# A change to a kernel

A Trainium2 kernel in raw Bass for eight cores. Each change is traced through the code before it is run; then its result is given, and at the end why.

## The inputs

From the reference program:

~~~python
D_MODEL = 2048
BATCH = 8
SEQ = 2048
DEPTH = 1
MIX_WIDTH = D_MODEL
POOL_WIDTH = D_MODEL // 2
POOL_WINDOWS = (2, 4, 8, 16)
POOL_GROUP = POOL_WIDTH // len(POOL_WINDOWS)
RET_WIDTH = MIX_WIDTH - POOL_WIDTH
RET_HEADS = 4
RET_HEAD_DIM = RET_WIDTH // RET_HEADS
RET_CHUNK = 128
ROPE_BASE = 10000.0
D_FF = -(-8 * D_MODEL // (3 * 256)) * 256
IN_WIDTH = POOL_WIDTH + 4 * RET_WIDTH
N_MOD = 6
EPS = 1e-6
kernel_name = 'hybrid_pool_retention_encoder_block'
def setup_inputs(seed: int = 0) -> dict:
    key = jax.random.key(seed)
    ks = jax.random.split(key, 20)
    f32 = jnp.float32
    L = DEPTH
    def nrm(k, shape, fan_in):
        return jax.random.normal(k, shape, f32) * (fan_in ** -0.5)
    base = np.log(-np.log(1.0 - 2.0 ** (-5.0 - np.arange(RET_HEADS)))).astype(np.float32)
    return {
        'x': jax.random.normal(ks[0], (BATCH, SEQ, D_MODEL), f32),
        'c': jax.random.normal(ks[1], (BATCH, D_MODEL), f32),
        'w_ada': nrm(ks[2], (L, D_MODEL, N_MOD * D_MODEL), D_MODEL),
        'b_ada': 0.02 * jax.random.normal(ks[3], (L, N_MOD * D_MODEL), f32),
        'norm1_g': 1.0 + 0.02 * jax.random.normal(ks[4], (L, D_MODEL), f32),
        'w_in': nrm(ks[5], (L, D_MODEL, IN_WIDTH), D_MODEL),
        'pool_w': nrm(ks[6], (L, len(POOL_WINDOWS), POOL_GROUP, POOL_GROUP), POOL_GROUP),
        'pool_scale': 1.0 + 0.02 * jax.random.normal(ks[7], (L, POOL_WIDTH), f32),
        'ret_decay_fwd': jnp.asarray(base)[None, :] + 0.05 * jax.random.normal(ks[8], (L, RET_HEADS), f32),
        'ret_decay_bwd': jnp.asarray(base)[None, :] + 0.05 * jax.random.normal(ks[9], (L, RET_HEADS), f32),
        'w_out': nrm(ks[10], (L, MIX_WIDTH, D_MODEL), MIX_WIDTH),
        'norm2_g': 1.0 + 0.02 * jax.random.normal(ks[11], (L, D_MODEL), f32),
        'w_gate': nrm(ks[12], (L, D_MODEL, D_FF), D_MODEL),
        'w_up': nrm(ks[13], (L, D_MODEL, D_FF), D_MODEL),
        'w_down': nrm(ks[14], (L, D_FF, D_MODEL), D_FF),
        'final_g': 1.0 + 0.02 * jax.random.normal(ks[15], (D_MODEL,), f32),
    }
~~~

## The kernel

This version passes the check below. Parts that the changes do not touch are left out, as marked.

~~~python
import numpy as np
import concourse.bass as bass
import concourse.mybir as mybir
from concourse.bass_utils import run_bass_kernel_spmd
F32 = mybir.dt.float32
BF16 = mybir.dt.bfloat16
U8 = mybir.dt.uint8
ALU = mybir.AluOpType
AF = mybir.ActivationFunctionType
AX = mybir.AxisListType
S = 2048
D = 2048
KC = 16
DFF = 5632
NFC = 44
NCH = 16
NH = 4
DH = 256
EPS = 1e-6
NCORES = 8
NDS = 6
NJP = NFC // 2
LN16 = -2.772588722239781
class Tally:
    def __init__(self, nc):
        self.nc = nc
        self.handle = {}
        self.count = {}
        self.value = {}
        self.final = False
    def sem(self, name):
        if name not in self.handle:
            self.handle[name] = self.nc.alloc_semaphore(name)
        return self.handle[name]
    def done(self, name, *event, by=1):
        h = self.sem(name)
        self.count[name] = self.count.get(name, 0) + by
        if event:
            if self.final:
                assert self.value[event] == (name, self.count[name]), event
            else:
                assert event not in self.value, event
                self.value[event] = (name, self.count[name])
        return h, by
    def landed(self, name, *event):
        return self.done(name, *event, by=16)
    def at(self, *event):
        if not self.final:
            return None, 1
        name, v = self.value[event]
        return self.handle[name], v
class Waits:
    def __init__(self, e):
        self.e = e
        self.top = {}
    def wait_ge(self, sem, v):
        if self.top.get(id(sem), 0) < v:
            self.top[id(sem)] = v
            self.e.wait_ge(sem, v)
class Count:
    def wait_ge(self, *a, **k):
        return self
    then_inc = matmul = transpose = activation = tensor_copy = tensor_tensor = tensor_scalar = wait_ge
    scalar_tensor_tensor = reciprocal = reduce_sum = memset = dma_start = wait_ge
class Arena:
    def __init__(self, nc, nbytes):
        self.t = nc.alloc_sbuf_tensor("arena", [128, nbytes], U8)
        self.n = nbytes
        self.off = 0
    def take(self, n):
        o = self.off
        self.off += (n + 63) // 64 * 64
        assert self.off <= self.n, f"SBUF arena overflow {self.off}>{self.n}"
        return o
    def at(self, off, shape, dtype, parts=128):
        esz = 2 if dtype == BF16 else 4
        ne = int(np.prod(shape))
        assert off + ne * esz <= self.n
        ap = self.t[0:parts, off:off + ne * esz].bitcast(dtype)
        if len(shape) == 2:
            ap = ap.rearrange("p (a b) -> p a b", b=shape[1])
        elif len(shape) == 3:
            ap = ap.rearrange("p (a b c) -> p a b c", b=shape[1], c=shape[2])
        return ap
    def alloc(self, shape, dtype, parts=128):
        esz = 2 if dtype == BF16 else 4
        return self.at(self.take(int(np.prod(shape)) * esz), shape, dtype, parts)
def v256(ap):
    return ap.rearrange("p (a b) -> p a b", b=256)
def v512(ap):
    return ap.rearrange("p (a b) -> p a b", b=512)
WIN_ORDER = [("p", 3), ("p", 2), ("p", 1), ("p", 0)] + [(c, h) for h in range(NH) for c in ("k", "v", "q", "g")]
WIN_BASE = {"p": 0, "q": 1024, "k": 2048, "v": 3072, "g": 4096}
WIN_SLOT = ["W0", "W1", "A0", "W1", "A0", "W0", "W1", "A0", "W0", "W1", "A0", "W0", "W1", "A0", "W0", "W1", "A0", "W0", "W1", "A0"]
SHIFT_SLOT = ["W2", "A1", "KVa", "KVb", "W2", "A1", "KVa", "W2"]
LANES = [(v, col) for v in (3, 4, 2) for col in range(KC)]
WO_ORDER = (0, 1, 3, 2, 4, 5, 6, 7)
GU_SEQ = [(0, 0), (0, 2), (0, 3), (1, 0), (1, 2), (1, 3), (0, 1), (1, 1)] + [(jp, tt) for jp in range(2, NJP) for tt in range(4)]
class Plan:
# ... lines 100 to 128 left out
    def add(self, *step):
        self.steps.append(step)
    def bank(self, b, *emptied_by):
        prior, self.freed[b] = self.freed[b], emptied_by
        return prior
    def stat(self, *used_by):
        s_ = self.nstat % 16
        self.nstat += 1
        prior, self.stat_used[s_] = self.stat_used.get(s_), used_by
        return s_, prior
    def grp(self, key, tile):
        g = self.ngrp
        self.ngrp += 1
        self.slab_end[key] = ("grp", g)
        self.tile_end[tile] = ("grp", g)
        return g, g % 3, self.bank(g % 3, "ev", g)
    def mod_slab(self, v, cb, bank):
        self.add("mod", v, cb, bank, self.bank(bank, "modT", v) if cb == 0 else None)
    def ada_load(self):
        if self.nada < 8:
            self.add("adaload", self.nada)
            self.nada += 1
    def lane_load(self):
        if self.nlane < len(LANES):
            self.add("laneload", self.nlane)
            self.nlane += 1
    def mod_jobs(self):
        for cb in range(8):
            self.mod_slab(0, cb, 3)
            if cb != 3:
                self.ada_load()
            yield
        for i in range(len(LANES)):
            self.add("laneA", i)
            yield
            self.add("laneB", i)
            self.lane_load()
            yield
    def mod_step(self):
        if self.nmod < 8 + 2 * len(LANES):
            next(self.jobs)
            self.nmod += 1
    def xload(self, m):
        self.add("xload", m)
    def norm(self, m):
        self.add("nrm", m, *self.stat("xn", m))
    def xtr(self, m):
        if m < NCH:
            self.add("xtr", m, self.bank(4, "hT", m, 0), self.bank(5, "hT", m, 1))
    def norm_ahead(self, m):
        if m < NCH:
            self.norm(m)
            if m + 4 < NCH:
                self.xload(m + 4)
    def prefetch(self, upto):
        while self.nwin < min(upto, len(WIN_ORDER)):
            self.add("winload", self.nwin)
            self.nwin += 1
    def pool_group(self, gi, fc, tt):
        g, b, fr = self.grp(("p", gi), tt)
        self.grp_of["p", gi, fc, tt] = g
        self.add("pgrp", gi, fc, tt, g, b, fr)
    def pool_win(self, gi, fc):
        for part in range(max(1, gi) if gi != 1 else 2):
            self.add("pwin", gi, fc, part)
            yield
    def pool_lin(self, gi):
        for tt in range(4):
            k = self.nstg
            self.nstg += 1
            bk = [4 + (2 * (k + 1) + dc) % 4 for dc in range(2)]
            self.add("plin", gi, tt, k, bk, [self.bank(bk[dc], "plev", gi, tt, dc) for dc in range(2)])
            yield
    def tables(self):
        self.add("tab0")
        for h in range(NH):
            for item in range(5):
                self.add("tab", h, item)
                yield
# ... lines 208 to 230 left out
        after = {0: (4,), 1: (5,), 2: (6, 7)}
# ... lines 232 to 258 left out
        def stream_a():
            yield from self.pool_win(3, 1)
            yield from self.pool_lin(3)
            self.add("pwload", 1)
            yield from self.pool_win(2, 0)
            yield from self.pool_win(2, 1)
            yield from self.pool_lin(2)
            self.add("pwload", 0)
        sa_ = stream_a()
        order = [(1, fc, tt) for fc in range(2) for tt in range(4)] + [(0, fc, tt) for tt in range(4) for fc in range(2)]
        for i, (gi, fc, tt) in enumerate(order):
# ... lines 270 to 291 left out
        for tt in range(4):
# ... lines 293 to 296 left out
    def cs_load(self):
        if self.ncs < 8 * NH:
            self.add("csload", self.ncs)
        self.ncs += 1
    def rope(self, c, h):
        for tt in range(4):
            i = self.nrope
            self.nrope += 1
            self.rope_of[i] = (c, h, tt)
            self.add("ropeA", c, h, tt, i, *self.grp((c, h), tt))
            yield
            self.add("ropeB", c, h, tt, i, *self.grp((c, h), tt))
            self.cs_load()
            yield
    def vals(self, h):
        for n2 in range(NCH // 2):
            g = self.grp(("v", h), n2 // 2)
            self.v_grp[h, n2] = g[0]
            self.add("vgrp", h, n2, *g)
            yield
    def gates(self, h):
        for tt in range(4):
            for fc in range(2):
                g = self.grp(("g", h), tt)
                self.g_grp[h, tt] = g[0]
                self.add("ggrp", h, tt, fc, *g)
                yield
    def flush(self):
        while self.late:
            self.add(*self.late.pop(0))
    def k_tr(self, h, ns_, dirn):
        j = (ns_[0] // 2) % 2
        self.add("ktr", h, ns_, dirn, self.bank(7, "kdt", h, dirn, ns_[-1]), self.kdt_used.get(j))
        for n in ns_:
            self.cast_of[h, dirn, n, "kdt"] = ("kdt", h, dirn, ns_[-1])
    def k_delta(self, h, n, dirn, first, bank):
        i = self.ns32
        self.ns32 += 1
        self.s32_of[i] = (h, dirn, n)
        self.add("kdelta", h, n, dirn, first, bank, i, self.cast_of[h, dirn, n, "kdt"], self.bank(bank, "S", i))
        self.kdt_used[(n // 2) % 2] = ("kdmm", h, dirn, n)
        self.late.append(("kcast", h, n, dirn, i))
    def bchain(self, h):
        prev = None
        for pr in [(14, 15), (12, 13), (10, 11), (8, 9), (6, 7), (4, 5), (2, 3), (1,), None]:
            if prev is not None:
                for q_, n in enumerate(sorted(prev, reverse=True)):
                    self.k_delta(h, n, "b", n == NCH - 1, 6 - q_)
            if pr is not None:
                self.k_tr(h, pr, "b")
                prev = pr
            else:
                self.k_tr(h, (0, 1), "f")
            yield
# ... lines 351 to 399 left out
        def stream_b():
            for gi in (1, 0):
                yield from self.pool_win(gi, 0)
                yield from self.pool_win(gi, 1)
                for _ in range(2):
                    yield
                yield from self.pool_lin(gi)
        def both(a, b):
            for g in (a, b):
                for _ in g:
                    yield
# ... lines 411 to 432 left out
        def out_round():
            if not self.live:
                return
            self.flush()
            if next(self.ocons, "end") == "end":
                self.live = False
# ... lines 439 to 484 left out
    def norm2_b(self, m, half, b, direct):
        self.direct[m] = direct
        self.add("n2tr", m, half, b, direct, self.bank(b, "h2e", m, half))
    def ring_load(self, kind, key):
        k = len(self.ring)
        self.ring.append(key)
        self.add("ringload", k, kind, key)
        return k
# ... lines 493 to 496 left out
        def lanes():
            for cb in range(8):
                k = self.ring_load("ada", ("ada5", cb))
                for t_ in range(2):
                    self.add("glane", 2 * cb + t_, k, t_)
                    self.ring_end[k] = ("modT", 5, 2 * cb + t_)
                    yield
        gl = lanes()
        loaded = {0: None}
        for q_, (jp, tt) in enumerate(GU_SEQ):
# ... lines 507 to 534 left out
                    self.add("bcast", 5, [(0, self.bank(0, "bc", 5, 0)), (4, self.bank(4, "bc", 5, 1)),
                                          (0, self.bank(0, "bc", 5, 2)), (4, self.bank(4, "bc", 5, 3))])
                if jq == 1:
                    self.add("fgload")
        assert ndown == 4 * NDS
        self.act_at = {(tt, jp): q_ for q_, (jp, tt) in enumerate(GU_SEQ)}
    def down(self):
        self.add("xoload", 0)
        for tt in range(4):
            if tt < 3:
                for g_ in range(NDS):
                    self.add("chload", tt + 1, g_, None)
            for db in range(4):
                bo = 4 - 4 * (db % 2)
                last = tt == 3 and db == 3
                fr = [self.bank(bo + m, "dne", tt, db, m) for m in range(4)]
                if last:
                    for jg in range(NDS):
                        self.add("lastload", jg)
                    for m in range(4):
                        self.add("dnlast", m, bo, fr[m])
                        self.add("fin", tt, db, m, bo)
                        self.add("finm", tt, m, *self.stat("fo", tt, m))
                else:
                    for jg in range(NDS):
                        k = self.ring_load("down", ("down", db, jg, tt))
                        self.ring_end[k] = ("dnmm", tt, db, jg)
                        self.add("dn", tt, db, jg, k, bo, fr if jg == 0 else None)
                    for m in range(4):
                        self.add("fin", tt, db, m, bo)
            if tt < 3:
                for m in range(4):
                    self.add("finm", tt, m, *self.stat("fo", tt, m))
                self.add("xoload", tt + 1)
def build_nc():
    nc = bass.Bass("TRN2", target_bir_lowering=False)
    def din(name, shape, dt=F32):
        return nc.dram_tensor(name, shape, dt, kind="ExternalInput").ap()
    x = din("x", [S, D])
    cT = din("cT", [128, KC])
    crow = din("crow", [D])
    w_ada = din("w_ada", [48, 128, 4096])
    b_ada = din("b_ada", [128, 6 * KC])
    g1n = din("g1n", [128, KC])
    g2n = din("g2n", [128, KC])
    fgr = din("fg", [D])
    w_in = din("w_in", [20, 128, 4096])
    pool_w = din("pool_w", [4, 256, 256])
    pscale = din("pscale", [128, 8])
    decay = din("decay", [128, 8])
    w_out = din("w_out", [8, 128, 4096])
    w_gate = din("w_gate", [22, 128, 4096])
    w_up = din("w_up", [22, 128, 4096])
    w_down = din("w_down", [4, 128, NFC * 512])
    cs = din("cs", [4, 128, 1024])
    cmat = din("cmat", [128, 514])
    edge = din("edge", [128, 64])
    identf = din("identf", [128, 128])
    out = nc.dram_tensor("out", [S, D], F32, kind="ExternalOutput").ap()
    catT = nc.dram_tensor("catT", [8, 128, KC - 2, 256], BF16).ap()
    wsc = nc.dram_tensor("wsc", [4 * NDS, 128, 4096], BF16).ap()
    x1d = nc.dram_tensor("x1d", [S, D], F32).ap()
    h2d = nc.dram_tensor("h2d", [NCH, 128, KC * 128], BF16).ap()
    actd = nc.dram_tensor("actd", [4, 128, NFC * 512], BF16).ap()
    ar = Arena(nc, 207 * 1024)
    PS = [nc.alloc_psum_tensor(f"ps{i}", [128, 512], F32) for i in range(8)]
    PSB = [p[:, :].bitcast(BF16) for p in PS]
# ... lines 602 to 635 left out
    L = S + 16
    LB = (L * 4 + 63) // 64 * 64
# ... lines 638 to 691 left out
    fg_bc = ar.at(o_hT + 7 * 8192, (D,), F32)
# ... lines 693 to 697 left out
    xo = [ar.at(o_, (D,), F32) for o_ in (o_x1, o_x1 + 8192, o_x1 + 16384, o_KV0)]
    junk5 = ar.at(o_X + 12288, (512,), BF16)
    plan = Plan()
    T = Tally(nc)
    done, landed, at = T.done, T.landed, T.at
    g_last = plan.slab_end["g", NH - 1]
    def st(s_, i):
        return stat[:, 4 * s_ + i:4 * s_ + i + 1]
    def nslab(jg):
        return min(8, NFC - jg * 8)
    def gu_slab(which, ld):
        return v256(pre[which] if ld is None else wo[ld[which] % 5])
    def tensor(e):
        w = Waits(e)
        def group(key, g, b, fr, fc, tt):
            if fr:
                w.wait_ge(*at(*fr))
            w.wait_ge(*at("win", *key))
            sl = v256(slab[WIN_SLOT[WIN_ORDER.index(key)]])
            for kc in range(KC):
                ins = e.matmul(PS[b][:, :], lhsT=sl[:, kc, fc * 128:(fc + 1) * 128], rhs=hT[tt][:, kc, :],
                               start=(kc == 0), stop=(kc == KC - 1))
            ins.then_inc(*done("pe", "grp", g))
        def shifted(tt):
            w.wait_ge(*at("sh", tt, 14))
            w.wait_ge(*at("sh", tt, 15))
# ... lines 724 to 915 left out
    def scalar(e):
        w = Waits(e)
        for kind, *a in plan.steps:
# ... lines 919 to 936 left out
            elif kind == "pgrp":
# ... lines 938 to 941 left out
                u = (3 - gi) % 2 * 2 + fc
                e.activation(out=upad[u][:, 8 + tt * 512:8 + (tt + 1) * 512], in_=PS[b][:, :], func=AF.Copy).then_inc(*done("act", "ev", g))
            elif kind == "plin":
                gi, tt, k, bk, _ = a
# ... lines 946 to 948 left out
                for dc in range(2):
                    w.wait_ge(*at("plmm", gi, tt, dc))
                    col = gi * 2 + dc
                    e.activation(out=stg[k % 2][:, :, dc, :], in_=PS[bk[dc]][:, :].rearrange("p (a b) -> p a b", b=256),
                                 func=AF.Copy, scale=psc_sb[:, col:col + 1]).then_inc(*done("act", "plev", gi, tt, dc))
            elif kind == "tab0":
                w.wait_ge(*at("dec"))
                e.activation(out=lg, in_=dec_sb, func=AF.Exp).then_inc(*done("act", "lg0"))
                w.wait_ge(*at("lg"))
                e.activation(out=cdec, in_=lg, func=AF.Exp, scale=128.0).then_inc(*done("act", "cdec"))
            elif kind == "tab":
                h, item = a
# ... lines 961 to 966 left out
                else:
                    o, i_ = kd[:, 4 * (item - 3) + h:4 * (item - 3) + h + 1], tm[:, 0:1]
                e.activation(out=o, in_=i_, func=AF.Exp).then_inc(*done("act", "tab", h, item))
            elif kind == "cact":
                w.wait_ge(*at("cin"))
                w.wait_ge(*at("modmm", 0, 7))
                e.activation(out=c_bc, in_=c_in, func=AF.Silu).then_inc(*done("act", "cbc"))
            elif kind == "shift":
                t, = a
                w.wait_ge(*at("modT", 0))
                w.wait_ge(*at(*plan.pool_tile_end[t]))
                for kc in range(2, KC, 3):
                    e.activation(out=hT[t][:, kc, :], in_=hT[t][:, kc, :], func=AF.Identity, bias=b1[:, kc:kc + 1]).then_inc(*done("act", "sh", t, kc))
            elif kind == "vgrp":
                h, n2, g, b, _ = a
# ... lines 982 to 986 left out
                e.activation(out=vtok[h % 2][:, n2 * 2:n2 * 2 + 2, :], in_=PS[b][:, :].rearrange("p (a b) -> p a b", b=256),
                             func=AF.Copy).then_inc(*done("act", "ev", g))
            elif kind == "ggrp":
                h, tt, fc, g, b, _ = a
# ... lines 991 to 993 left out
                else:
                    w.wait_ge(*at("ot", h - 1, NCH - 1))
                e.activation(out=sgT[:, fc, tt * 512:(tt + 1) * 512], in_=PS[b][:, :], func=AF.Silu).then_inc(*done("act", "ev", g))
            elif kind == "ktr":
                h, ns_, dirn, _, used = a
# ... lines 999 to 1006 left out
                e.activation(out=kdt2[(ns_[0] // 2) % 2][:, c0:c1], in_=PSB[7][:, c0:c1], func=AF.Copy,
                             scale=kd[:, col:col + 1]).then_inc(*done("act", "kdt", h, dirn, ns_[-1]))
            elif kind == "kcast":
                h, n, dirn, i = a
# ... lines 1011 to 1017 left out
                else:
                    if h > 0:
                        w.wait_ge(*at("omm", h - 1, n - 1))
                    o = Sb_all[:, n - 1, :]
                e.activation(out=o, in_=S32[i % 2], func=AF.Copy).then_inc(*done("act", "cast", h, dirn, n))
            elif kind == "outmm":
                h, n, s_, prior, _ = a
# ... lines 1025 to 1029 left out
                elif h > 0:
                    w.wait_ge(*at("otr", h - 1, NCH - 2 + n))
                e.activation(out=retn[n % 2], in_=PS[5][:, 0:256], func=AF.Square, accum_out=st(s_, 0)).then_inc(*done("act", "oss", h, n))
                w.wait_ge(*at("oss", h, n))
                e.activation(out=st(s_, 1), in_=st(s_, 0), func=AF.Sqrt, scale=1.0 / DH, bias=epsb).then_inc(*done("act", "osd", h, n))
            elif kind == "outnorm":
                h, n, s_ = a
                w.wait_ge(*at("ors", h, n))
                e.activation(out=retn[n % 2], in_=PS[5][:, 0:256], func=AF.Copy, scale=st(s_, 2)).then_inc(*done("act", "retn", h, n))
            elif kind == "bcast":
                v, banks = a
                w.wait_ge(*at(*g_last))
                for q_, (b, _) in enumerate(banks):
                    w.wait_ge(*at("bcmm", v, q_))
                    e.activation(out=g1_bc[:, q_ * 512:(q_ + 1) * 512], in_=PS[b][:, :], func=AF.Copy).then_inc(*done("act", "bc", v, q_))
            elif kind == "n2":
                m, s_, prior = a
# ... lines 1047 to 1049 left out
                w.wait_ge(*at("modT", *LANES[-1]))
                e.activation(out=junk, in_=x1[m % 3], func=AF.Square, accum_out=st(s_, 0)).then_inc(*done("act", "n2ss", m))
                w.wait_ge(*at("n2ss", m))
                e.activation(out=st(s_, 1), in_=st(s_, 0), func=AF.Sqrt, scale=1.0 / D, bias=epsb).then_inc(*done("act", "n2sd", m))
            elif kind == "n2tr":
                m, half, b, direct, _ = a
# ... lines 1056 to 1063 left out
                        o = (h2T[m // 4][:, m % 4] if direct else h2m)[:, kc, :]
                        ins = e.activation(out=o, in_=PSB[b][:, kc * 128:(kc + 1) * 128], func=AF.Identity, scale=a2[:, kc:kc + 1], bias=b2[:, kc:kc + 1])
                        if kc < 7:
                            ins.then_inc(*done("act"))
                        else:
                            ins.then_inc(*done("act", "h2e", m, 0))
            elif kind == "cact4":
                w.wait_ge(*at("cin4"))
                e.activation(out=c_bc, in_=c_in4, func=AF.Silu).then_inc(*done("act", "cbc4"))
            elif kind == "gu":
                q_, jp, tt, ld, sl = a
                for jj in range(2):
                    w.wait_ge(*at("gumm", q_, jj, 0))
                    if q_ > 0:
                        w.wait_ge(*at("am", q_ - 1, jj))
                    else:
                        w.wait_ge(*at("xn2", NCH - 2))
                        w.wait_ge(*at("x1st", NCH - 2))
                    e.activation(out=sgt[jj], in_=PS[sl[jj][0]][:, :], func=AF.Silu).then_inc(*done("act", "sg", q_, jj))
            elif kind == "fin":
                tt, db, m, bo = a
                w.wait_ge(*at("xof", tt, db, m))
                if tt or db or m:
                    w.wait_ge(*at("fss", *divmod(((tt * 4 + db) * 4 + m - 1) // 4, 4), (m - 1) % 4))
                e.activation(out=junk5, in_=xo[m][:, db * 512:(db + 1) * 512], func=AF.Square,
                             accum_out=ssq[:, m * 4 + db:m * 4 + db + 1]).then_inc(*done("act", "fss", tt, db, m))
            elif kind == "finm":
                tt, m, s_, prior = a
                w.wait_ge(*at("fsum", tt, m))
                e.activation(out=st(s_, 1), in_=st(s_, 0), func=AF.Sqrt, scale=1.0 / D, bias=epsb).then_inc(*done("act", "fsd", tt, m))
    def vector(e):
        w = Waits(e)
        def lane_half(fl, i, half):
            sl = slice(half * 1024, half * 1024 + 1024)
            return e.scalar_tensor_tensor(out=fl[:, sl], in0=fl[:, sl], scalar=1.0, in1=c_bc[:, sl], op0=ALU.mult, op1=ALU.mult,
                                          accum_out=macc[:, i % 2, half:half + 1])
        def lane_sum(v, col, i):
            return e.scalar_tensor_tensor(out=modT[:, v, col:col + 1], in0=macc[:, i % 2, 0:1], scalar=macc[:, i % 2, 1:2],
                                          in1=bT[:, v, col:col + 1], op0=ALU.add, op1=ALU.add)
        def pool_part(gi, fc, part):
            up = upad[(3 - gi) % 2 * 2 + fc]
            buf = (sa, sb)
            if part == 0:
                for tt in range(4):
                    w.wait_ge(*at("ev", plan.grp_of["p", gi, fc, tt]))
                if gi < 3 or fc > 0:
                    w.wait_ge(*at("pooled", *((gi, 0) if fc else (gi + 1, 1))))
                e.tensor_tensor(out=sa[:, 1:L], in0=up[:, 0:L - 1], in1=up[:, 1:L], op=ALU.add).then_inc(*done("dve", "win", gi, fc, 0))
            cur, lo = 0, 1
            for i, sh in enumerate((1, 2, 4)[:gi]):
                nlo = lo + sh
                hi = L - nlo
                if part == (1, 1, 2)[i]:
                    w.wait_ge(*at("win", gi, fc, i))
                    e.tensor_tensor(out=buf[1 - cur][:, nlo:hi], in0=buf[cur][:, nlo - sh:hi - sh], in1=buf[cur][:, nlo + sh:hi + sh],
                                    op=ALU.add).then_inc(*done("dve", "win", gi, fc, i + 1))
                cur, lo = 1 - cur, nlo
            if part == (0, 1, 1, 2)[gi]:
                cu, po = buf[cur], pooledT[:, fc, :]
                w.wait_ge(*at("win", gi, fc, gi))
                if gi < 3:
                    w.wait_ge(*at("plmm", gi + 1, 3, 1))
                e.scalar_tensor_tensor(out=po, in0=cu[:, 8:8 + S], scalar=1.0 / (2 << gi), in1=up[:, 8:8 + S],
                                       op0=ALU.mult, op1=ALU.subtract).then_inc(*done("dve", "pooled0", gi, fc))
                w.wait_ge(*at("edge"))
                for sd, c0 in ((0, 8), (1, S)):
                    ev = etmp[:, sd * 8:sd * 8 + 8]
                    e.tensor_tensor(out=ev, in0=cu[:, c0:c0 + 8], in1=edge_sb[:, gi, sd, :], op=ALU.mult).then_inc(*done("dve", "edged", gi, fc, sd))
                    w.wait_ge(*at("edged", gi, fc, sd))
                    e.tensor_tensor(out=po[:, c0 - 8:c0], in0=ev, in1=up[:, c0:c0 + 8],
                                    op=ALU.subtract).then_inc(*(done("dve", "pooled", gi, fc) if sd else done("dve")))
        for kind, *a in plan.steps:
# ... lines 1136 to 1145 left out
            elif kind == "nrm":
                m, s_, _ = a
                w.wait_ge(*at("xsd", m))
                e.reciprocal(out=st(s_, 2), in_=st(s_, 1)).then_inc(*done("dve", "xrs", m))
                w.wait_ge(*at("xrs", m))
                if m >= 3:
                    w.wait_ge(*at("xT", m - 3, 1))
                e.tensor_scalar(out=xh[m % 3], in0=xt[m % 4], scalar1=st(s_, 2), scalar2=None, op0=ALU.mult).then_inc(*done("dve", "xn", m))
            elif kind == "xtr":
                m = a[0]
# ... lines 1156 to 1159 left out
            elif kind == "a1":
                w.wait_ge(*at("modT", 1))
                w.wait_ge(*at("g1n"))
                e.scalar_tensor_tensor(out=a1, in0=modT[:, 1, :], scalar=1.0, in1=g1n_sb, op0=ALU.add, op1=ALU.mult).then_inc(*done("dve", "a1"))
            elif kind == "scale":
                t, = a
                w.wait_ge(*at("a1"))
                w.wait_ge(*at("hT", 4 * t + 3, 1))
                for kc in range(KC):
                    if kc % 3 != 2:
                        e.tensor_scalar(out=hT[t][:, kc, :], in0=hT[t][:, kc, :], scalar1=a1[:, kc:kc + 1], scalar2=None,
                                        op0=ALU.mult).then_inc(*done("dve", "sc", t, kc))
            elif kind == "pgrp":
                gi, fc, tt, g, b, _ = a
# ... lines 1174 to 1179 left out
            elif kind == "tab0":
                w.wait_ge(*at("lg0"))
                e.tensor_scalar(out=lg, in0=lg, scalar1=-1.0, scalar2=None, op0=ALU.mult).then_inc(*done("dve", "lg"))
            elif kind == "tab":
                h, item = a
# ... lines 1185 to 1191 left out
                if item == 0:
                    e.tensor_scalar(out=tm[:, 0:128], in0=cm[:, 0:128], scalar1=lf, scalar2=LN16, op0=ALU.mult, op1=ALU.add).then_inc(*done("dve", "taba", h))
                    w.wait_ge(*at("taba", h))
                    ins = e.scalar_tensor_tensor(out=tm[:, 0:128], in0=cm[:, 128:256], scalar=lb, in1=tm[:, 0:128], op0=ALU.mult, op1=ALU.add)
# ... lines 1196 to 1222 left out
            elif kind == "ropeA":
# ... lines 1224 to 1228 left out
                else:
                    w.wait_ge(*at("roped", *plan.rope_of[i - 1]))
                e.tensor_tensor(out=rt[0], in0=PS[b][:, :], in1=csb[i % 2][:, 0, :], op=ALU.mult).then_inc(*done("dve"))
                e.tensor_tensor(out=rt[1], in0=PS[b][:, :], in1=csb[i % 2][:, 1, :], op=ALU.mult).then_inc(*done("dve", "ev", g))
            elif kind == "ropeB":
                c, h, tt, i, g, b, _ = a
# ... lines 1235 to 1243 left out
                elif c == "q":
                    w.wait_ge(*at("smm", h - 1, NCH - 1))
                e.tensor_tensor(out=rt[2], in0=PS[b][:, :], in1=csb[i % 2][:, 1, :], op=ALU.mult).then_inc(*done("dve", "rope2", i))
                w.wait_ge(*at("rope2", i))
                e.tensor_tensor(out=dst[:, 0, sl], in0=rt[0], in1=rt[2], op=ALU.subtract).then_inc(*done("dve", "rope3", i))
                w.wait_ge(*at("rope3", i))
                e.tensor_tensor(out=rt[2], in0=PS[b][:, :], in1=csb[i % 2][:, 0, :], op=ALU.mult).then_inc(*done("dve", "ev", g))
                w.wait_ge(*at("ev", g))
                e.tensor_tensor(out=dst[:, 1, sl], in0=rt[1], in1=rt[2], op=ALU.add).then_inc(*done("dve", "roped", c, h, tt))
            elif kind == "kdelta":
# ... lines 1254 to 1259 left out
                else:
                    col = h if dirn == "f" else 4 + h
                    w.wait_ge(*at("S", i - 1))
                    e.scalar_tensor_tensor(out=S32[i % 2], in0=S32[(i - 1) % 2], scalar=cdec[:, col:col + 1], in1=PS[b][:, :],
                                           op0=ALU.mult, op1=ALU.add).then_inc(*done("dve", "S", i))
            elif kind == "scores":
                h, n, _ = a
# ... lines 1267 to 1272 left out
                w.wait_ge(*at("roped", "q", h, n // 4))
                e.tensor_tensor(out=PTm[n % 2], in0=PS[4][:, 0:128], in1=DmT[:, h, :], op=ALU.mult).then_inc(*done("dve", "PTm", h, n))
                e.tensor_tensor(out=qfb[n % 2], in0=qT[:, :, ns].unsqueeze(1).to_broadcast([128, 2, 2, 128]),
                                in1=rowfb[:, h].unsqueeze(2).to_broadcast([128, 2, 2, 128]), op=ALU.mult).then_inc(*done("dve", "qfb", h, n))
            elif kind == "outnorm":
                h, n, s_ = a
                w.wait_ge(*at("osd", h, n))
                e.reciprocal(out=st(s_, 2), in_=st(s_, 1)).then_inc(*done("dve", "ors", h, n))
            elif kind == "outtr":
                h, n, _ = a
                ns = slice(n * 128, (n + 1) * 128)
                w.wait_ge(*at("otr", h, n))
                w.wait_ge(*at("ev", plan.g_grp[h, n // 4]))
                r4 = (n // 2) % 3
                if h == NH - 1:
# ... lines 1288 to 1296 left out
                e.tensor_tensor(out=dst, in0=PSB[3][:, 0:256].rearrange("p (a b) -> p a b", b=128), in1=sgT[:, :, ns],
                                op=ALU.mult).then_inc(*done("dve", "ot", h, n))
            elif kind == "a2":
                w.wait_ge(*at("modT", 4, KC - 1))
                w.wait_ge(*at("g2n"))
                e.scalar_tensor_tensor(out=a2, in0=modT[:, 4, :], scalar=1.0, in1=g2n_sb, op0=ALU.add, op1=ALU.mult).then_inc(*done("dve", "a2"))
            elif kind == "wout":
                m, db, k, b, _ = a
# ... lines 1305 to 1308 left out
                if k >= 2:
                    w.wait_ge(*at("x1f", (k - 2) // 4, (k - 2) % 4))
                e.tensor_tensor(out=tmpA[k % 2], in0=PS[b][:, :], in1=g1_bc[:, ds_], op=ALU.mult).then_inc(*done("dve", "wo", m, db))
                w.wait_ge(*at("wo", m, db))
                e.tensor_tensor(out=x1[m % 3][:, ds_], in0=x1[m % 3][:, ds_], in1=tmpA[k % 2], op=ALU.add).then_inc(*done("dve", "x1f", m, db))
            elif kind == "n2late":
                m, s_ = a
                w.wait_ge(*at("n2sd", m))
                e.reciprocal(out=st(s_, 2), in_=st(s_, 1)).then_inc(*done("dve", "n2rs", m))
                w.wait_ge(*at("n2rs", m))
                if m >= 2:
                    w.wait_ge(*at("n2tr", m - 2, 1))
                else:
                    w.wait_ge(*at(*g_last))
                e.tensor_scalar(out=xh[m % 2], in0=x1[m % 3], scalar1=st(s_, 2), scalar2=None, op0=ALU.mult).then_inc(*done("dve", "xn2", m))
            elif kind == "n2tr":
                m, half, b, direct, _ = a
# ... lines 1326 to 1340 left out
            elif kind == "gu":
                q_, jp, tt, ld, sl = a
                ai = q_ % 6
                for jj in range(2):
# ... lines 1345 to 1348 left out
                    else:
                        w.wait_ge(*at("x1st", NCH - 1 if ai < 4 else NCH - 2))
                        w.wait_ge(*at("xn2", NCH - 1))
                    e.tensor_tensor(out=ast[ai][:, jj, :], in0=PS[sl[jj][0] + 1][:, :], in1=sgt[jj], op=ALU.mult).then_inc(*done("dve", "am", q_, jj))
            elif kind == "glane":
                i, k, t_ = a
# ... lines 1355 to 1357 left out
                if i >= 2:
                    w.wait_ge(*at("modT", 5, i - 2))
                for half in range(2):
                    lane_half(fl, i, half).then_inc(*done("dve", "glane", i, half))
                w.wait_ge(*at("glane", i, 1))
                lane_sum(5, i, i).then_inc(*done("dve", "modT", 5, i))
            elif kind == "fin":
                tt, db, m, bo = a
                ds_ = slice(db * 512, (db + 1) * 512)
                k = (tt * 4 + db) * 4 + m
                if tt == 3 and db == 3:
                    w.wait_ge(*at("dnlastmm", m))
                else:
                    w.wait_ge(*at("dnmm", tt, db, NDS - 1))
                w.wait_ge(*at("bc", 5, 3))
                w.wait_ge(*at("xo", tt, m))
                if k >= 2:
                    w.wait_ge(*at("xof", (k - 2) // 16, (k - 2) // 4 % 4, (k - 2) % 4))
                e.tensor_tensor(out=tmpA[k % 2], in0=PS[bo + m][:, :], in1=g2_bc[:, ds_], op=ALU.mult).then_inc(*done("dve", "dne", tt, db, m))
                w.wait_ge(*at("dne", tt, db, m))
                e.tensor_tensor(out=xo[m][:, ds_], in0=xo[m][:, ds_], in1=tmpA[k % 2], op=ALU.add).then_inc(*done("dve", "xof", tt, db, m))
            elif kind == "finm":
                tt, m, s_, prior = a
                w.wait_ge(*at("fss", tt, 3, m))
                w.wait_ge(*at(*prior))
                e.reduce_sum(out=st(s_, 0), in_=ssq[:, m * 4:m * 4 + 4], axis=AX.X).then_inc(*done("dve", "fsum", tt, m))
                w.wait_ge(*at("fsd", tt, m))
                e.reciprocal(out=st(s_, 2), in_=st(s_, 1)).then_inc(*done("dve", "frs", tt, m))
                w.wait_ge(*at("fg"))
                w.wait_ge(*at("frs", tt, m))
                e.scalar_tensor_tensor(out=xo[m], in0=xo[m], scalar=st(s_, 2), in1=fg_bc, op0=ALU.mult, op1=ALU.mult).then_inc(*done("dve", "fo", tt, m))
    def gpsimd(e):
        w = Waits(e)
        for kind, *a in plan.steps:
            if kind == "sc1load":
                cb, = a
                e.dma_start(out=SC1[cb], in_=w_ada[8 + cb]).then_inc(*landed(f"dt{cb}" if cb < 7 else "dW2", "ada", 1, cb))
            elif kind == "adaload":
                cb, = a
                n_ = SHIFT_SLOT[cb]
                if cb in (0, 4, 7):
                    w.wait_ge(*at("modmm", 1, 7) if cb == 0 else at("modmm", 0, 0 if cb == 4 else 4))
                elif cb == 1:
                    w.wait_ge(*at("xT", 14, 1))
                    w.wait_ge(*at("xsd", 15))
                elif cb == 5:
                    w.wait_ge(*at("modmm", 0, 1))
                elif cb == 6:
                    w.wait_ge(*at("modmm", 0, 2))
                else:
                    w.wait_ge(*at("xn", 12 if cb == 2 else 13))
                e.dma_start(out=slab[n_], in_=w_ada[cb]).then_inc(*landed("d" + n_, "ada", 0, cb))
            elif kind == "laneload":
                i, = a
                v, col = LANES[i]
                if i >= 3:
                    w.wait_ge(*at("lane1", i - 3))
                else:
                    w.wait_ge(*at("modmm", 0, 7))
                e.dma_start(out=lane[i % 3], in_=w_ada[v * 8 + col // 2][:, (col % 2) * 2048:(col % 2) * 2048 + 2048]).then_inc(*landed(f"dln{i % 3}", "lane", i))
            elif kind == "winload":
# ... lines 1419 to 1483 left out
    def sync(e):
        w = Waits(e)
        for kind, *a in plan.steps:
# ... lines 1487 to 1571 left out
            elif kind == "fgload":
                w.wait_ge(*at("womm", NCH - 1, 3))
                e.dma_start(out=fg_bc, in_=fgr.partition_broadcast(128)).then_inc(*landed("dfg", "fg"))
            elif kind == "gu":
                q_, jp, tt, _, _ = a
                w.wait_ge(*at("am", q_, 1))
                e.dma_start(out=actd[tt][:, jp * 1024:(jp + 1) * 1024], in_=ast[q_ % 6].rearrange("p a b -> p (a b)")).then_inc(*landed(f"dast{q_ % 6}", "act", q_))
            elif kind == "chload":
                tt, g_, q_ = a
                s_ = tt % 2
                n = nslab(g_) * 512
                if q_ is not None:
                    w.wait_ge(*at("gumm", q_, 1, 1))
                elif tt == 1:
                    w.wait_ge(*at("gumm", len(GU_SEQ) - 1, 1, 1))
                else:
                    w.wait_ge(*at("dnmm", tt - 2, 3, g_))
                for jp in range(4 * g_, min(4 * g_ + 4, NJP)):
                    w.wait_ge(*at("act", plan.act_at[tt, jp]))
                e.dma_start(out=chunk[s_][g_][:, 0:n], in_=actd[tt][:, g_ * 4096:g_ * 4096 + n]).then_inc(*landed(f"dch{s_}{g_}", "ch", tt, g_))
            elif kind == "xoload":
                tt, = a
                for m in range(4):
                    r0 = (tt * 4 + m) * 128
                    if tt == 0:
                        for q_ in range(len(GU_SEQ) - 6, len(GU_SEQ)):
                            w.wait_ge(*at("act", q_))
                        w.wait_ge(*at("gumm", len(GU_SEQ) - 1, 1, 1))
                    else:
                        w.wait_ge(*at("out", tt - 1, m))
                    w.wait_ge(*at("x1st", tt * 4 + m))
                    e.dma_start(out=xo[m], in_=x1d[r0:r0 + 128, :]).then_inc(*landed(f"dxo{m}", "xo", tt, m))
            elif kind == "finm":
                tt, m = a[0], a[1]
                r0 = (tt * 4 + m) * 128
                w.wait_ge(*at("fo", tt, m))
                e.dma_start(out=out[r0:r0 + 128, :], in_=xo[m]).then_inc(*landed(f"dout{m}", "out", tt, m))
        for m in range(4):
            w.wait_ge(*at("out", 3, m))
    for program in (tensor, scalar, vector, gpsimd, sync):
        program(Count())
    T.final = True
    T.count = {}
    with nc.Block() as blk:
        @blk.tensor
        def _(e):
            tensor(e)
        @blk.scalar
        def _(e):
            scalar(e)
        @blk.vector
        def _(e):
            vector(e)
        @blk.gpsimd
        def _(e):
            gpsimd(e)
        @blk.sync
        def _(e):
            sync(e)
    return nc
def _consts():
    half = 128
    inv = (1.0 / (np.float32(10000.0) ** np.linspace(0.0, 1.0, half, dtype=np.float32))).astype(np.float32)
    ang = (np.arange(S, dtype=np.float32)[:, None] * inv[None, :]).astype(np.float32)
    cs = np.stack([np.cos(ang).T, np.sin(ang).T], axis=1).astype(np.float32)
    cs = np.ascontiguousarray(cs.reshape(128, 2, 4, 512).transpose(2, 0, 1, 3)).reshape(4, 128, 1024)
    j = np.arange(128)[:, None]
    i = np.arange(128)[None, :]
    cm = np.zeros((128, 514), np.float32)
# ... lines 1641 to 1655 left out
_NC_CACHE = {}
# ... lines 1657 to 1691 left out
~~~

## The check

Each version is built for the chip and then run in the instruction-level simulator with its race detector on. The run must end, and the outputs must be finite and agree with the reference within bounds. A version can fail by a data race, a semaphore race, a deadlock, NaN or inf, wrong values, a read of memory that it has not written, or a refusal by the build. The simulator fills memory that was never written with NaN and refuses most reads of bytes that still belong to an earlier tile. The race detector takes semaphore waits and drains, with what follows from them, as order. Queue order serves between TensorE's matmuls and transposes, except in the row-tile case below; on another engine it does not order a compute instruction's write after an earlier compute instruction's read, whatever the distance. It also counts as data races, when nothing orders them, two engines on one PSUM bank and 32-partition quadrant, reads included; two matmuls from different row tiles of one tiling mode into one bank and quadrant; and two Pool instructions in which different Q7 cores both read or both write the same 16 partitions, the cores being counted from each operand's start partition. A wait on an engine's compute instruction covers its earlier compute instructions. Most reads of SBUF or PSUM bytes last written under another tensor's name are refused, padding included.

## Change 1, to the kernel above

~~~diff
--- before.py
+++ after.py
@@ -562,6 +562,8 @@
                         self.add("dn", tt, db, jg, k, bo, fr if jg == 0 else None)
                     for m in range(4):
                         self.add("fin", tt, db, m, bo)
+                        if tt == 3 and db == 2:
+                            self.add("gain", m)
             if tt < 3:
                 for m in range(4):
                     self.add("finm", tt, m, *self.stat("fo", tt, m))
@@ -1091,6 +1093,10 @@
                 tt, m, s_, prior = a
                 w.wait_ge(*at("fsum", tt, m))
                 e.activation(out=st(s_, 1), in_=st(s_, 0), func=AF.Sqrt, scale=1.0 / D, bias=epsb).then_inc(*done("act", "fsd", tt, m))
+                if tt == 3:
+                    w.wait_ge(*at("gained", m))
+                    w.wait_ge(*at("frs", tt, m))
+                    e.activation(out=xo[m][:, 0:1024], in_=xo[m][:, 0:1024], func=AF.Copy, scale=st(s_, 2)).then_inc(*done("act", "foA", m))
     def vector(e):
         w = Waits(e)
         def lane_half(fl, i, half):
@@ -1385,7 +1391,19 @@
                 e.reciprocal(out=st(s_, 2), in_=st(s_, 1)).then_inc(*done("dve", "frs", tt, m))
                 w.wait_ge(*at("fg"))
                 w.wait_ge(*at("frs", tt, m))
-                e.scalar_tensor_tensor(out=xo[m], in0=xo[m], scalar=st(s_, 2), in1=fg_bc, op0=ALU.mult, op1=ALU.mult).then_inc(*done("dve", "fo", tt, m))
+                if tt < 3:
+                    e.scalar_tensor_tensor(out=xo[m], in0=xo[m], scalar=st(s_, 2), in1=fg_bc, op0=ALU.mult, op1=ALU.mult).then_inc(*done("dve", "fo", tt, m))
+                else:
+                    e.scalar_tensor_tensor(out=xo[m][:, 1536:2048], in0=xo[m][:, 1536:2048], scalar=st(s_, 2), in1=fg_bc[:, 1536:2048],
+                                           op0=ALU.mult, op1=ALU.mult).then_inc(*done("dve", "foC", m))
+                    w.wait_ge(*at("gained", m))
+                    e.tensor_scalar(out=xo[m][:, 1024:1536], in0=xo[m][:, 1024:1536], scalar1=st(s_, 2), scalar2=None,
+                                    op0=ALU.mult).then_inc(*done("dve", "fo", tt, m))
+            elif kind == "gain":
+                m, = a
+                w.wait_ge(*at("fss", 3, 2, m))
+                w.wait_ge(*at("fg"))
+                e.tensor_tensor(out=xo[m][:, 0:1536], in0=xo[m][:, 0:1536], in1=fg_bc[:, 0:1536], op=ALU.mult).then_inc(*done("dve", "gained", m))
     def gpsimd(e):
         w = Waits(e)
         for kind, *a in plan.steps:
@@ -1604,10 +1622,15 @@
             elif kind == "finm":
                 tt, m = a[0], a[1]
                 r0 = (tt * 4 + m) * 128
-                w.wait_ge(*at("fo", tt, m))
-                e.dma_start(out=out[r0:r0 + 128, :], in_=xo[m]).then_inc(*landed(f"dout{m}", "out", tt, m))
+                if tt < 3:
+                    w.wait_ge(*at("fo", tt, m))
+                    e.dma_start(out=out[r0:r0 + 128, :], in_=xo[m]).then_inc(*landed(f"dout{m}", "out", tt, m))
+                else:
+                    for c0, c1, ev in ((1536, 2048, ("foC", m)), (1024, 1536, ("fo", 3, m)), (0, 1024, ("foA", m))):
+                        w.wait_ge(*at(*ev))
+                        e.dma_start(out=out[r0:r0 + 128, c0:c1], in_=xo[m][:, c0:c1]).then_inc(*landed(f"dout{m}", "out", 3, m, c0))
         for m in range(4):
-            w.wait_ge(*at("out", 3, m))
+            w.wait_ge(*at("out", 3, m, 0))
     for program in (tensor, scalar, vector, gpsimd, sync):
         program(Count())
     T.final = True
~~~

### Trace

**Step 1. The hunks in diff order.**
- Hunk 1, `Plan.down`: after each `("fin", 3, 2, m, 4)` a step `("gain", m)` is added, giving four new steps.
- Hunk 2, scalar `finm`: for tt = 3, after `fsd`, two waits and an in-place Copy activation on `xo[m][:, 0:1024]` with scale `st(s_, 2)`. It increments `act` under event `("foA", m)`.
- Hunk 3, vector `finm`: the single full-width multiply stays for tt < 3. For tt = 3 it becomes `foC` on columns 1536:2048 and a `tensor_scalar` on 1024:1536, which now carries `("fo", 3, m)`. A `gain` branch multiplies `xo[m][:, 0:1536]` by `fg_bc[:, 0:1536]` under `("gained", m)`.
- Hunk 4, sync `finm`: for tt = 3, three column DMAs on `dout{m}`, with events `("out", 3, m, c0)`. The closing wait names `("out", 3, m, 0)`.
- No buffer, bank or semaphore is allocated.

**Step 2. Events and counters.** `done` asserts that an event is new on the counting pass and has the same value on the second. The keys `("gained", m)`, `("foC", m)` and `("foA", m)` for m = 0..3 are each made once. `("fo", 3, m)` is still made once, now by the `tensor_scalar`. `("out", 3, m)` no longer exists; who asks for it? `xoload` asks `at("out", tt - 1, m)` for tt = 1..3, so only tiles 0..2, and the closing loop asks for the c0 = 0 key, which the tuple's last entry `(0, 1024, ("foA", m))` makes. Counts on `dve` and `act` move for later instructions, but both passes recompute them. The other engines ignore kinds they do not name, as printed branches do with `finm` on tensor-free chains. Some chain lines are left out.

**Step 3. Does `gain` read and overwrite xo too early?** Plan order in tt = 3, db = 2 is fin 0, gain 0, fin 1, gain 1, and so on. Take m = 0. `fin` on vector writes `xo[0][:, 1024:1536]` and increments `xof(3,2,0)`. Scalar waits for that, squares the same columns and increments `fss(3,2,0)`. `gain` waits `at("fss", 3, 2, m)`. That count covers earlier scalar instructions, so the squares of columns 0:512 (`fss(3,0,0)`) and 512:1024 (`fss(3,1,0)`) are complete as well. The scalar's wait on `xof(3,2,0)` carries the vector writes of columns 0:1536 along. The in-place write therefore follows every reader and writer of its range, and the sum of squares is taken on ungained values. For m = 3 the same indices apply with `fss(3,2,3)`.

**Step 4. Does `gain` stall a cycle?** Vector stands at gain m until scalar finishes `fss(3,2,m)`. Scalar's `fin(3,2,m)` waits `xof(3,2,m)`, already issued ahead of gain m, and the previous `fss`: for m = 0, k = 56, 55 // 4 = 13 gives (3,1) and index 3. None of these depends on a gain. The wait on `fg` was already met in `finm` of tt = 0. There is no cycle here.

**Step 5. Do db = 3 accesses collide with the gained columns?** `fin(3,3,m)` uses `ds_ = slice(1536, 2048)`, and the gain stops at 1536. `tmpA` for k = 60 waits `xof` of k − 2 = 58, i.e. (3,2,2), and gain does not touch `tmpA`. The scalar's square for db = 3 reads 1536:2048 only. These are disjoint bytes.

**Step 6. Vector `finm` at tt = 3, m = 0.** It waits `fss(3,3,0)`, sums into `st(s_,0)`, waits `fsd`, takes the reciprocal into `st(s_,2)`, then waits `frs`. `foC` reads and writes 1536:2048, whose last writer `xof(3,3,0)` and last reader `fss(3,3,0)` both precede by the first wait. Then `at("gained", m)` is asked. Its `dve` value is lower than that of `frs`, so `Waits` drops it; is the order lost? No: a wait on the later `frs` increment covers the earlier gain. The `tensor_scalar` on 1024:1536 thus follows the gain. It multiplies by the reciprocal only, while `foC` applies the gain itself: each column gets `fg` once.

**Step 7. Scalar `finm` at tt = 3.** Scalar has waited `fsum`, which is after gain m on `dve`, so `gained` is covered again and the wait is dropped by `top`. Then it waits `frs`, so `st(s_, 2)` is complete before the activation reads it as scale. This matters because the VectorE page of the Trainium skill warns that operands read without a semaphore can be stale. The activation handles columns 0:1024 and the vector handles 1024:1536 and 1536:2048 concurrently, with no shared bytes written. Both only read `st(s_, 2)`. Form: `AF.Copy` with a per-partition scale is already the `outnorm` form, and the ScalarE page gives scale as a `[128,1]` pointer operand.

**Step 8. Deadlock between the two `finm` parts.** Vector reciprocal needs `fsd`, scalar's Sqrt needs `fsum`, and scalar's Copy needs `frs`. Vector never waits `foA` directly; it reaches `fss(3,3,1)`, which scalar issues after Copy 0. Copy 0 needs only `frs(3,0)`, which vector has passed by then. `fin(3,3,1)` on scalar needs `xof(3,3,1)`, which vector issues after `fo(3,0)`, and that waits on nothing from scalar's later queue. The chain moves forward.

**Step 9. Stat slot life.** `stat("fo", tt, m)` marks the slot free at `fo`, yet scalar also reads `st(s_, 2)` for `foA`. Would a later user overwrite it early? Slots cycle by 16, and tt = 3 takes the last four; `down` ends there, so no later use exists.

**Step 10. The three DMAs.** Each waits its own event: `foC`, `fo`, `foA`. Reads are of disjoint columns, after the final write to each. `fo` follows `foC` on `dve`, and `foA` is on `act`. Destinations in `out` are disjoint. `xo` is not reloaded.

**Step 11. Semaphore `dout{m}`.** Tiles 0..2 give 16, 32, 48. `xoload(1)`, `(2)`, `(3)` wait for those in sync's own queue, before the next DMA on it is issued. Then three DMAs raise it to 64, 80, 96 in any mix. The DMA page warns that in-flight DMAs sharing a semaphore can fill each other's intermediate counts. The only wait left asks for 16·(3+3) = 96, which needs every increment, so no intermediate value is trusted and all three pieces have landed by the end.

**Step 12. Legality and data.** `gain` has two SBUF inputs, all starting at partition 0. `fg_bc` is F32, 2048 wide, written by `fgload` long before. All operands are F32 in SBUF. Nothing is refused on printed rules.

**Step 13. Weighing.** No fault has been found. The riskiest new access is the in-place gain over columns that scalar squares, closed by `w.wait_ge(*at("fss", 3, 2, m))`. Next is the shared `dout{m}`, closed by waiting for the full 96. The omitted chain lines do not bear on these buffers as far as the printed ones show. The forecast is that the version will pass.

Verdict before the run: it passes the check (chance of passing: 94 in 100).

### Result

The version passed the check. It also gave the right result on a Trainium2 chip.

## Why change 1 passed

A near version failed with a semaphore race:

~~~text
SemaphoreRace: SP (I-22649) waits for semaphore $206 dout0 >= 64, which can be met by SP (I-22626) (incremented it to 64) and also by SP (I-22630) (incremented it to 96): on hardware the wait may pass after either.
~~~

From that version to this one:

~~~diff
--- before.py
+++ after.py
@@ -1631,6 +1631,5 @@
                         e.dma_start(out=out[r0:r0 + 128, c0:c1], in_=xo[m][:, c0:c1]).then_inc(*landed(f"dout{m}", "out", 3, m, c0))
         for m in range(4):
-            for c0 in (1536, 1024, 0):
-                w.wait_ge(*at("out", 3, m, c0))
+            w.wait_ge(*at("out", 3, m, 0))
     for program in (tensor, scalar, vector, gpsimd, sync):
         program(Count())
~~~

The place most likely to break was the shared semaphore `dout{m}`. Tiles 0 to 2 leave it at 48. For tt = 3 the three column DMAs, issued without a wait for one another's landing, raise it by 16 each to 64, 80 and 96, and the Trainium skill's DMA page says that nothing orders the completion of such DMAs and that one's engine increments can fill another's count.

The near version waited in turn for `at("out", 3, m, c0)` with c0 of 1536, 1024 and 0, that is 64, 80 and 96. Its message names `dout0 >= 64`, which the DMA counted to 64 or the one counted to 96 may meet. The passing version keeps only `w.wait_ge(*at("out", 3, m, 0))`: 96 is the full total, so only all three increments meet it. The rule comes from the message and the DMA page. The near version still waited for 96 last, so its output would probably be whole on a chip (not run).

The other risk, the in-place `gain` over squared columns, is held by `w.wait_ge(*at("fss", 3, 2, m))`: the squares of columns 0 to 1535 are finished before the gain is applied.

The trace in hindsight. One sentence of step 4 is too broad: "None of these depends on a gain" holds for m = 0, but for m of 1 to 3 the vector queue issues `xof(3,2,m)` after gain m − 1. There is still no cycle, because gain m − 1 waits only for `fss(3,2,m − 1)` and `fg`. Step 11 decided the case: 48 after tiles 0 to 2, then 64, 80 and 96, with only the full total trusted, which is exactly the line in which the near version differs. Steps 3, 6 and 7 close the in-place gain and its order after `xof` and `fss`; recounting k = 56 (previous `fss` at (3,1), index 3) and k = 60 (wait on (3,2,2)) gives the same. Step 2 assumes that the tensor, scalar, gpsimd and sync loops pass over `gain`, which partly rests on left-out lines; the pass settles that doubt.

To carry over. When one output DMA is split into several that raise the same semaphore, check that every wait on it asks for the total of all increments in flight, apart from those ordered after the wait or after the increments that it counts, since an intermediate count of unordered increments does not show which piece has landed.
